# A change to a kernel

A Trainium2 kernel in raw Bass. Each change is traced through the code before it is run; then its result is given, and at the end why.

## The inputs

From the reference program:

~~~python
D_MODEL = 1024
BATCH = 1
SEQ = 256
DEPTH = 1
DEC_BATCH = 8
DEC_SEQ = 4
PAST_LEN = 2048
PAGE_SIZE = 128
CHUNK = 128
A_GROUPS = 8
A_WIDTH = D_MODEL
A_GROUP_DIM = A_WIDTH // A_GROUPS
CONV_CH = D_MODEL
CONV_WIDTH = 31
N_EXPERTS = 32
TOP_K = 4
D_EXPERT = D_MODEL
SWIGLU_LIMIT = 7.0
SWIGLU_ALPHA = 1.702
EXPERT_BLOCK = 128
EPS = 1e-5
PROJ_COLS = 2 * A_WIDTH + 2 * CONV_CH + 2 * D_MODEL
kernel_name = "gated_chunk_gmlp_conformer_moe_step"
_drawn_inputs = setup_inputs
def setup_inputs(seed: int = 0) -> dict:
    key = jax.random.key(seed)
    ks = iter(jax.random.split(key, 40))
    def nrm(shape, scale):
        return jax.random.normal(next(ks), shape, jnp.float32) * scale
    L, D, E, F = DEPTH, D_MODEL, N_EXPERTS, D_EXPERT
    return {
        "x_prompt": nrm((BATCH, SEQ, D), 1.0),
        "x_sample": nrm((DEC_BATCH, DEC_SEQ, D), 1.0),
        "cache_conv": nrm((L, DEC_BATCH, CONV_WIDTH - 1, CONV_CH), 0.5),
        "norm_mix_g": 1.0 + nrm((L, D), 0.02),
        "w_in": nrm((L, D, PROJ_COLS), D ** -0.5),
        "ln_v_g": 1.0 + nrm((L, A_WIDTH), 0.02),
        "ln_v_b": nrm((L, A_WIDTH), 0.02),
        "w_spatial": nrm((L, A_GROUPS, CHUNK, CHUNK), CHUNK ** -0.5),
        "b_spatial": 1.0 + nrm((L, A_GROUPS, CHUNK), 0.02),
        "w_branch_a": nrm((L, A_WIDTH, D), A_WIDTH ** -0.5),
        "conv_w": nrm((L, CONV_WIDTH, CONV_CH), CONV_WIDTH ** -0.5),
        "conv_b": nrm((L, CONV_CH), 0.02),
        "ln_conv_g": 1.0 + nrm((L, CONV_CH), 0.02),
        "ln_conv_b": nrm((L, CONV_CH), 0.02),
        "w_branch_b": nrm((L, CONV_CH, D), CONV_CH ** -0.5),
        "b_branch_b": nrm((L, D), 0.02),
        "b_gate_a": nrm((L, D), 0.02),
        "b_gate_b": nrm((L, D), 0.02),
        "w_out": nrm((L, D, D), D ** -0.5),
        "norm_ffn_g": 1.0 + nrm((L, D), 0.02),
        "w_router": nrm((L, D, E), D ** -0.5),
        "b_router": nrm((L, E), 0.01),
        "w_up": nrm((L, E, D, 2 * F), D ** -0.5),
        "b_up": nrm((L, E, 2 * F), 0.02),
        "w_down": nrm((L, E, F, D), F ** -0.5),
        "b_down": nrm((L, E, D), 0.02),
        "norm_final_g": 1.0 + nrm((D,), 0.02),
    }
def setup_inputs(seed=0):
    import zlib
    import numpy as np
    out = dict(_drawn_inputs(seed))
    spreads = {}
    factors = {'b_gate_a': 3.257, 'b_up': 5.465, 'b_down': 6.231, 'norm_final_g': 2.784}
    for name, (base, spread) in spreads.items():
        noise = np.random.default_rng([zlib.crc32(name.encode()), seed]).standard_normal(out[name].shape)
        drawn = base * np.exp(spread * noise) if base else spread * noise
        out[name] = __import__('jax').numpy.asarray(drawn.astype(out[name].dtype))
    for name, factor in factors.items():
        out[name] = (out[name] * factor).astype(out[name].dtype)
    return out
~~~

## The kernel

This version passes the check below. Parts that the changes do not touch are left out, as marked.

~~~python
import concourse.bass as bass
from concourse import mybir
from contextlib import ExitStack
F32 = mybir.dt.float32
I32 = mybir.dt.int32
ALU = mybir.AluOpType
ACT = mybir.ActivationFunctionType
AX = mybir.AxisListType
P = 128
D = 1024
KC = D // P
SEQ = 256
DB, DS = 8, 4
NS = DB * DS
T = SEQ + NS
NT = 3
ROWS = [P, P, NS]
W = 31
HIST = W - 1
SEG = HIST + DS
CB = HIST + SEQ + DB * SEG
G = 8
NE = 32
TOPK = 4
BLK = NE
QN = P // BLK
MAX_ROUNDS = -(-T // BLK)
MAX_ITEMS = NE + (T * TOPK) // BLK
COLUMN_MAX = MAX_ROUNDS * NE * NE - 1
FIXED = 2
SPREAD = 19
ROUND_BITS = 15 * NE
SLOTS = 12
SLOT = 2048
UP_SLOTS = 8
DOWN_SLOTS = SLOTS - UP_SLOTS
PARKED = 6
MIX_BLOCKS = 36
FILLS = MIX_BLOCKS // SLOTS
EPS = 1e-5
LIMIT = 7.0
ALPHA = 1.702
ABSENT = 4096.0
SENTINEL = 3.0e38
def token_slices(tt):
    return slice(tt * P, tt * P + ROWS[tt])
# ... lines 47 to 50 left out
        src = w_in[0, :, start:start + 256]
# ... lines 52 to 54 left out
        src = w_in[0, :, start:start + 256]
    elif n < 32:
        w = [w_b, w_a][(n - 24) // 4]
        src = w[0, :, (n % 4) * 256:(n % 4) * 256 + 256]
# ... lines 59 to 61 left out
def hybrid_layer(nc, a, out):
    with ExitStack() as ctx:
        def sb(name, shape, dt=F32):
            return ctx.enter_context(nc.sbuf_tensor(name, shape, dt))
        def sem(name):
            return ctx.enter_context(nc.semaphore(name))
        ring = sb("ring", [P, SLOTS, SLOT])
        xt = sb("xt", [P, 2, D])
        xq = sb("xq", [P, 256])
        stage = sb("stage", [P, NT, D])
# ... lines 72 to 74 left out
        ones = sb("ones", [P, P])
        below = sb("below", [P, P])
        slot_ids = sb("slot_ids", [P, MAX_ROUNDS * BLK + BLK])
# ... lines 78 to 84 left out
        WT = sb("WT", [P, G, P])
        WS = sb("WS", [NS, G, NS])
        bmask = sb("bmask", [NS, DB])
        same_row = sb("same_row", [P, QN, NS])
        below_q = sb("below_q", [NS, QN, NS])
        rep4 = sb("rep4", [DS, DB, DS])
        tmpc = sb("tmpc", [P, 2, T])
# ... lines 92 to 106 left out
        big = sb("big", [P, KC * CB])
        R1 = sb("R1", [P, KC * T])
        R2 = sb("R2", [P, KC * T])
        R3 = sb("R3", [P, KC * T])
        R4 = sb("R4", [P, KC * T])
        def view(t, c):
            return t[:, :].rearrange("p (c t) -> p c t", c=c)
# ... lines 114 to 132 left out
        def carve(region, n, rows=P):
            lo = pos[region]
            pos[region] = lo + n
            assert pos[region] <= regs[region].shape[1]
            return regs[region][0:rows, lo:lo + n]
# ... lines 138 to 149 left out
        mask = carve("prod", NT * NE).rearrange("p (t e) -> p t e", t=NT)
        gates = carve("prod", NT * NE).rearrange("p (t e) -> p t e", t=NT)
        rankm = carve("prod", NT * NE).rearrange("p (t e) -> p t e", t=NT)
        need = carve("prod", MAX_ROUNDS - 1, NE)
        key_row, less = (carve("prod", NE, NE) for _ in range(2))
        placed = carve("prod", 2 * NE, NE)
        key_col, rank, place, blocks = (carve("prod", 1, NE) for _ in range(4))
        ends, started, begins = (carve("prod", NE) for _ in range(3))
        item_place, item_expert, item_begin, item_column = (carve("prod", 1) for _ in range(4))
        parked = (big[:, 0:SLOT], big[:, SLOT:2 * SLOT], R1[:, 0:SLOT], R2[:, 0:SLOT], R4[:, 0:SLOT], R3[:, 0:SLOT])
        fing = spb[:].rearrange("p g i -> p (g i)")
        fingq = R3[:, SLOT:SLOT + 256]
        stageq = stage[:, 2, 0:256]
        banks = ctx.enter_context(nc.psum_tensor("banks", [P, 8, 512], F32))
        bank = [banks[:, i, :] for i in range(8)]
        UP, TB, XB, DN = bank[0:4]
        low, high = banks[:, 0:4, :], banks[:, 4:8, :]
        row_out = (high[:, :, 0:256], high[:, :, 256:512])
        tail_out = (high[:, :, 0:256], low[:, :, 0:256])
# ... lines 169 to 171 left out
        parked_full = [sem(f"parked_full{k}") for k in range(PARKED)]
# ... lines 173 to 177 left out
        stored, v_stored, st_stored = sem("stored"), sem("v_stored"), sem("st_stored")
# ... lines 179 to 202 left out
        row_mask, wr_scaled, counted = sem("row_mask"), sem("wr_scaled"), sem("counted")
# ... lines 204 to 209 left out
        logits_ready, shifted, exped, routed, first_selected = (
            sem(n) for n in ("logits_ready", "shifted", "exped", "routed", "first_selected"))
        rank_ready, gT_ready, items_known = sem("rank_ready"), sem("gT_ready"), sem("items_known")
# ... lines 213 to 223 left out
        dve_step, act_step = sem("dve_step"), sem("act_step")
        NORM_MIX, GATE_A, GATE_B, B_B, CONV_B, LNC_G, LNC_B, NORM_FFN = range(8)
        vec_names = ["norm_mix_g", "b_gate_a", "b_gate_b", "b_branch_b", "conv_b", "ln_conv_g",
                     "ln_conv_b", "norm_ffn_g"]
        def col(v, c):
            return cols[:, v, c:c + 1]
        def make_link(eng, s):
            n = [0]
            def link(ins, base=None):
                n[0] += 1
                ins.then_inc(s, 1)
                eng.wait_ge(s, n[0] if base is None else base + n[0])
            link.count = n
            return link
        def mix_block_used(n):
            if n < 8:
                return c_proj, 2 * n + 2
            if n < 24:
                return proj, 2 * (n - 8) + 2
            if n < 32:
                return (yb_ready, ya_ready)[(n - 24) // 4], 2 * (n % 4) + 2
            return mo_ready, 5
        dev_inv = prod[:].rearrange("p b t k -> p (b t k)")[:, 0:T]
        def root(dst, src, scale, done=rooted):
            nc.scalar.activation(dst, src, ACT.Sqrt, bias=eps_col[0:src.shape[0], :], scale=scale
                                 ).then_inc(done, 1)
        def load_root_table():
            nc.scalar.activation(ss[:, 15:16], eps_col[:], ACT.Sqrt, bias=eps_col[:], scale=1.0)
        def copy_v(act, c):
            b = bank[4 + c % 2]
            act.wait_ge(v_transposed, c + 1)
            nc.scalar.copy(stage[:, 0:2, c * P:(c + 1) * P], b[:, 0:2 * P].rearrange("p (t d) -> p t d", t=2)
                           ).then_inc(v_rows, 1)
            nc.scalar.copy(stage[0:NS, 2, c * P:(c + 1) * P], b[0:NS, 2 * P:3 * P]).then_inc(v_rows, 1)
        def add_output(dve, rows, tt):
            dst = xt[:, tt, :].rearrange("p (q n) -> p q n", q=QN)
            nc.vector.tensor_tensor(dst, dst, rows, ALU.add).then_inc(y_added, 1)
        def add_quarters(dve, rows):
            nc.vector.tensor_tensor(xq[:], xq[:], rows, ALU.add).then_inc(y_added, 1)
        def turn_v(pe, tr, c):
            if c == 0:
                pe.wait_ge(gate_sig, KC)
                pe.wait_ge(glu_ready, KC)
            pe.wait_ge(act_evac, c + 1)
            if c >= 2:
                pe.wait_ge(v_rows, 2 * (c - 1))
            for tt in range(NT):
                ins = tr(bank[4 + c % 2][0:ROWS[tt], tt * P:(tt + 1) * P], tmpc[:, c % 2, token_slices(tt)])
            ins.then_inc(v_transposed, 1)
        block = ctx.enter_context(nc.Block())
        @block.sync
        def _(sp):
            def load(dst, src, done):
                sp.dma_start(dst, src).then_inc(done, 16)
            def load_block(n):
                if n >= SLOTS:
                    sp.wait_ge(*mix_block_used(n - SLOTS))
                load(ring[:, n % SLOTS, :].rearrange("p (k n) -> p k n", k=KC if n < 32 else 2),
                     mix_block_source(n, a["w_in"], a["w_branch_a"], a["w_branch_b"], a["w_out"]),
                     slot_full[n % SLOTS])
            for tt in range(2):
                load(xt[:, tt, :], a["x_prompt"][0, tt * P:(tt + 1) * P, :], x_in[tt])
            load(xs_rows, a["x_sample"].rearrange("b t d -> (b t) d"), x_in[2])
            for v, name in enumerate(vec_names[4:8]):
                load(vecrows[(4 + v) * KC:(5 + v) * KC, :], a[name][0].rearrange("(c p) -> c p", p=P), vec_in)
            for n in range(4):
                load_block(n)
            cache = a["cache_conv"][0].rearrange("b h c -> (b h) c")
            for h in range(2):
                load(cache_rows[:, h, :], cache[h * 4 * HIST:(h + 1) * 4 * HIST, :], cache_in)
            load(cw_rows, a["conv_w"][0], cw_in)
            load(bup_rows, a["b_up"][0], bup_in)
            load(wsp, a["w_spatial"][0].rearrange("g i j -> i g j"), wsp_in)
            for n in range(4, 8):
                load_block(n)
            load(lnv_g, a["ln_v_g"].to_broadcast([P, D]), lnv_in)
            load(lnv_b, a["ln_v_b"].to_broadcast([P, D]), lnv_in)
            load(wr[:], a["w_router"][0].rearrange("(k p) e -> p k e", p=P), wr_in)
            load(br[:], a["b_router"].to_broadcast([P, NE]), wr_in)
            for n in range(8, SLOTS):
                load_block(n)
            for q in range(QN):
                load(xq[q * NS:(q + 1) * NS, :], a["x_sample"].rearrange("b t d -> (b t) d")[:, q * 256:(q + 1) * 256],
# ... lines 307 to 312 left out
            def load_slot(e, k):
                if k < UP_SLOTS:
                    src = a["w_up"][0, bass.ds(e, 1), k * P:(k + 1) * P, :].rearrange("e p n -> (e p) n")
                    dst = ring[:, k, :]
                else:
                    j = k - UP_SLOTS
                    src = a["w_down"][0, bass.ds(e, 1), j * 256:(j + 1) * 256, :].rearrange(
                        "e (p h) n -> p (e h n)", p=P)
                    dst = ring[:, k, :]
                sp.dma_start(dst, src).then_inc(slot_full[k], 16)
            def load_parked(e, k):
                src = a["w_up"][0, bass.ds(e, 1), k * P:(k + 1) * P, :].rearrange("e p n -> (e p) n")
                sp.dma_start(parked[k], src).then_inc(parked_full[k], 16)
            def release_parked(before):
                for k in range(PARKED):
                    sp.wait_ge(up_used, before * UP_SLOTS + (k + 1))
                    sp.sem_inc(released, 1)
            def load_up_rest(e, before):
                for k in range(PARKED, UP_SLOTS):
                    sp.wait_ge(up_used, before * UP_SLOTS + (k + 1))
                    load_slot(e, k)
            def load_down(e, before):
                for j in range(DOWN_SLOTS):
                    sp.wait_ge(down_used, before * DOWN_SLOTS + (j + 1))
                    load_slot(e, UP_SLOTS + j)
            def load_parked_again(place, after, ks):
                for k in ks:
                    sp.wait_ge(slot_full[k], place * 16 + 16 * FILLS)
                    load_parked(after, k)
            for k in range(UP_SLOTS):
                sp.wait_ge(*mix_block_used(MIX_BLOCKS - SLOTS + k))
                load_slot(0, k)
            sp.wait_ge(ya_evac, 2 * KC)
            for k in range(PARKED - 1):
                load_parked(1, k)
            for k in range(UP_SLOTS, SLOTS):
                sp.wait_ge(*mix_block_used(MIX_BLOCKS - SLOTS + k))
                load_slot(0, k)
            load_parked(1, PARKED - 1)
            sp.wait_ge(before_known, 1)
            with sp.Fori(1, NE - 1) as place:
                before = sp.value_load(items_before[0:1, bass.ds(place - 1, 1)], min_val=0, max_val=MAX_ITEMS)
                here = sp.value_load(order[0:1, bass.ds(place, 1)], min_val=0, max_val=NE - 1)
# ... lines 356 to 375 left out
            sp.wait_ge(old_rows_stored, 16)
            sp.wait_ge(v_stored, 16)
            sp.wait_ge(st_stored, 16 * (1 + DB))
        @block.gpsimd
        def _(pool):
            nc.gpsimd.memset(cprompt[:, :, 0:HIST], 0.0).then_inc(history_zero, 1)
            nc.gpsimd.memset(ident[:], 0.0).then_inc(const_step, 1)
            nc.gpsimd.memset(ones[:], 1.0).then_inc(const_step, 1)
            nc.gpsimd.memset(below[:], 1.0).then_inc(const_step, 1)
            nc.gpsimd.memset(mean_w[:], 1.0 / D).then_inc(const_step, 1)
            nc.gpsimd.memset(bmask[:], 1.0).then_inc(const_step, 1)
            nc.gpsimd.memset(eps_col[:], EPS).then_inc(const_ready, 1)
            nc.gpsimd.iota(slot_ids[:], [[1, MAX_ROUNDS * BLK + BLK]], base=0, channel_multiplier=0,
                           allow_small_or_imprecise_dtypes=True).then_inc(const_step, 1)
            nc.gpsimd.iota(item_ids[:], [[0, 1]], base=0, channel_multiplier=1,
                           allow_small_or_imprecise_dtypes=True).then_inc(const_step, 1)
            nc.gpsimd.iota(key_bias[:], [[1, NE]], base=0, channel_multiplier=0,
                           allow_small_or_imprecise_dtypes=True).then_inc(order_step, 1)
            nc.gpsimd.memset(movable[:], 1.0).then_inc(order_step, 1)
            nc.gpsimd.memset(first_place[:], float(FIXED)).then_inc(order_step, 1)
            pool.wait_ge(const_step, 7)
            nc.gpsimd.affine_select(out=ident[:], in_=ident[:], compare_op=ALU.not_equal, fill=1.0, base=0,
                                    pattern=[[-1, P]], channel_multiplier=1).then_inc(const_ready, 1)
            nc.gpsimd.affine_select(out=below[:], in_=below[:], compare_op=ALU.is_gt, fill=0.0, base=0,
                                    pattern=[[1, P]], channel_multiplier=-1).then_inc(const_ready, 1)
            nc.gpsimd.affine_select(out=bmask[:], in_=bmask[:], compare_op=ALU.is_ge, fill=0.0, base=0,
                                    pattern=[[-DS, DB]], channel_multiplier=1).then_inc(const_step, 1)
            pool.wait_ge(const_step, 8)
            nc.gpsimd.affine_select(out=bmask[:], in_=bmask[:], compare_op=ALU.is_ge, fill=0.0, base=DS - 1,
                                    pattern=[[DS, DB]], channel_multiplier=-1).then_inc(const_ready, 1)
            pool.wait_ge(order_step, 3)
            nc.gpsimd.memset(key_bias[:, 0:FIXED], SENTINEL).then_inc(order_const, 1)
            nc.gpsimd.memset(movable[0:FIXED, :], 0.0).then_inc(order_const, 1)
            nc.gpsimd.tensor_copy(first_place[0:FIXED, :], item_ids[0:FIXED, :]).then_inc(order_const, 1)
            for r in range(NE - FIXED):
                p = (SPREAD * r + NE - FIXED - 1) % (NE - FIXED)
                ins = nc.gpsimd.memset(rank_at[:, p:p + 1], float(r))
            ins.then_inc(order_const, 1)
            pool.wait_ge(glu_ready, KC)
            nc.gpsimd.tensor_copy(glu_tail[:].rearrange("p c (b t) -> p c b t", b=DB),
                                  csample[:, :, :, HIST:SEG]).then_inc(tail_packed, 1)
            for_rows = a["cache_conv"][0, :, DS:HIST, :]
            pool.dma_start(out["conv_state_sample"][0, :, 0:HIST - DS, :], for_rows
                           ).then_inc(old_rows_stored, 16)
            pool.wait_ge(small_copied, 3)
            nc.gpsimd.affine_select(out=WT[:], in_=WT[:], compare_op=ALU.is_ge, fill=0.0, base=0,
                                    pattern=[[0, G], [1, P]], channel_multiplier=-1).then_inc(wt_masked, 1)
            pool.wait_ge(wr_in, 32)
            pool.wait_ge(evac_early, 1)
            nc.gpsimd.tensor_tensor(wr[:], wr[:], cols[:, NORM_FFN, :].unsqueeze(2).to_broadcast([P, KC, NE]), ALU.mult
                                    ).then_inc(wr_scaled, 1)
            for c in range(KC):
                if c >= 1:
                    pool.wait_ge(prod_used, c)
                for t in range(DS):
                    nc.gpsimd.tensor_tensor(prod[:, :, t, :], csample[:, c, :, t:t + W],
                                            convw[:, c:c + 1, :].to_broadcast([P, DB, W]), ALU.mult
                                            ).then_inc(prod_ready, 1)
            for e in range(1, NE):
                for k in range(PARKED):
                    pool.wait_ge(parked_full[k], 16 * e)
                    pool.wait_ge(released, (e - 1) * PARKED + k + 1)
                    for h in range(4):
                        ins = nc.gpsimd.tensor_copy(ring[:, k, h * 512:(h + 1) * 512], parked[k][:, h * 512:(h + 1) * 512])
                    ins.then_inc(slot_full[k], 16)
        @block.scalar
        def _(act):
            for v, name in enumerate(vec_names[0:4]):
                act.dma_start(vecrows[v * KC:(v + 1) * KC, :], a[name][0].rearrange("(c p) -> c p", p=P)
                              ).then_inc(vec_in, 16)
            act.wait_ge(pads_zero, 1)
            nc.scalar.activation(ss[:, 15:16], ss[:, 14:15], ACT.Sqrt)
            act.wait_ge(const_ready, 4)
# ... lines 449 to 465 left out
            for n in range(4 * KC):
# ... lines 467 to 469 left out
                if kind == 0:
                    if c < 2:
                        act.wait_ge(glu_ready, KC - 1 + c)
                    else:
                        act.wait_ge(v_transposed, c - 1)
                    nc.scalar.activation(tmpc[:, c % 2, :], src, ACT.Gelu).then_inc(act_evac, 1)
                    if c >= 1:
                        copy_v(act, c - 1)
                elif kind == 1:
                    if c == 0:
                        copy_v(act, KC - 1)
                    if c == 0:
                        act.wait_ge(small_copied, 3)
                    nc.scalar.activation(uT[:, c, :], src, ACT.Gelu).then_inc(act_evac, 1)
                    if c == 0:
                        for h in range(2):
# ... lines 486 to 491 left out
                                           ).then_inc(st_ready, 1)
                        act.wait_ge(st_ready, 4)
                        act.dma_start(out["conv_state_prompt"][0, 0], st_rows[0:HIST, 0, :]).then_inc(st_stored, 16)
                        for b in range(DB):
                            act.dma_start(out["conv_state_sample"][0, b, HIST - DS:HIST, :],
                                          st_rows[b * DS:(b + 1) * DS, 1, :]).then_inc(st_stored, 16)
                elif kind == 2:
                    if c == 0:
                        act.wait_ge(st_stored, 16 * (1 + DB))
                    if c == 2:
                        act.wait_ge(v_stats, 1)
                        root(ss[:, 8:10], mv[:, 0:2, 1], 1.0)
                        root(ss[0:NS, 10:11], mv[0:NS, 2, 1:2], 1.0)
                    nc.scalar.activation(gaT[:, c, :], src, ACT.Sigmoid, bias=col(GATE_A, c)).then_inc(act_evac, 1)
                else:
                    if c == 0:
                        act.wait_ge(v_normed, NT)
                        act.wait_ge(centered, 1)
                        nc.scalar.activation(sq, conv, ACT.Square).then_inc(sq_ready, 1)
                    if c == 4:
                        act.wait_ge(var_ready, 1)
                        root(dev_inv, bank[5][:, 0:T], 1.0)
                    nc.scalar.activation(gbT[:, c, :], src, ACT.Sigmoid, bias=col(GATE_B, c)).then_inc(act_evac, 1)
            act.wait_ge(v_normed, NT)
            act.dma_start(out["chunk_v_sample"].rearrange("l b t d -> (l b t) d"), stage[0:NS, 2, :]
                          ).then_inc(v_stored, 16)
            act.wait_ge(conv_normed, 1)
            for c in range(KC):
# ... lines 520 to 522 left out
            def take_turned(tt, h):
                act.wait_ge(x2_transposed, 2 * tt + h + 1)
                nc.scalar.copy(hT[:, 4 * h:4 * h + 4, token_slices(tt)], bank[1 + h][:, :].rearrange("p (k t) -> p k t", k=4)
                               ).then_inc(h2T_ready, 1)
            def square_rows(tt):
                act.wait_ge(x2_ready, 2 * tt + 2)
                nc.scalar.activation(stage[:, tt, :], xt[:, tt, :], ACT.Square, accum_out=ss[:, tt:tt + 1]
                                     ).then_inc(squared2, 1)
                act.wait_ge(squared2, tt + 1)
                root(ss[:, 4 + tt:5 + tt], ss[:, tt:tt + 1], 1.0 / D, rooted2)
# ... lines 533 to 541 left out
            take_turned(1, 1)
            act.wait_ge(v_stored, 16)
            act.wait_ge(x2_ready, 5)
            nc.scalar.activation(stageq, xq[:], ACT.Square, accum_out=ss[:, 2:3]).then_inc(quarters_squared, 1)
# ... lines 546 to 557 left out
            def take_rows(i):
                act.wait_ge(gathered, i + 1)
                nc.scalar.copy(xg, XB[:, 0:256]).then_inc(rows_ready, 1)
            def take_raw(i):
                act.wait_ge(up_used, i * UP_SLOTS + UP_SLOTS)
                nc.scalar.copy(raw, UP[:, :]).then_inc(raw_ready, 1)
            def finish(i):
                act.wait_ge(g1_ready, i + 1)
                nc.scalar.activation(sg.rearrange("p (c t) -> p c t", c=4), lin.rearrange("p (c t) -> p c t", c=4)[:, :, 0:64],
                                     ACT.Sigmoid, scale=ALPHA).then_inc(sig_ready, 1)
                act.wait_ge(combT_turned, i + 1)
                nc.scalar.copy(combT, TB[:, 0:T]).then_inc(combT_ready, 1)
                act.wait_ge(down_used, i * DOWN_SLOTS + DOWN_SLOTS)
                nc.scalar.copy(out_sb, DN[:, 0:256]).then_inc(out_ready, 1)
# ... lines 572 to 595 left out
        def _(dve):
            link = make_link(dve, dve_step)
            V = nc.vector
# ... lines 599 to 636 left out
            def select(column):
                rank0 = column // NE & ROUND_BITS
                expert = column // NE & (NE - 1)
                for tt in range(NT):
                    ins = V.tensor_scalar(sel[:, tt, :], slot_ids[:, bass.ds(rank0, BLK)],
                                          rankm[:, tt, bass.ds(expert, 1)], None, ALU.is_equal)
                ins.then_inc(sel_ready, 1)
            def select_weighted(column):
                rank0 = column // NE & ROUND_BITS
                expert = column // NE & (NE - 1)
                for tt in range(NT):
                    ins = V.tensor_scalar(comb[:, tt], slot_ids[:, bass.ds(rank0, BLK)].unsqueeze(1).to_broadcast([P, QN, BLK]),
                                          rankm[:, tt, bass.ds(expert, 1)], gates[:, tt, bass.ds(expert, 1)],
                                          ALU.is_equal, ALU.mult)
                ins.then_inc(comb_ready, 1)
            def take_x(i):
                dve.wait_ge(rows_turned, i + 1)
                V.tensor_tensor(xT, XB[:, 256:512].rearrange("p (k t) -> p k t", k=KC),
                                cols[:, NORM_FFN, :].unsqueeze(2).to_broadcast([P, KC, BLK]), ALU.mult
                                ).then_inc(xT_ready, 1)
            def gate(c):
                dve.wait_ge(gate_sig, c + 1)
                val = bank[4 * (c // 2 % 2) + c % 2]
                V.tensor_tensor(cprompt[:, c, HIST:HIST + SEQ], val[:, 0:SEQ], tmpc[:, c % 2, 0:SEQ], ALU.mult)
                V.tensor_tensor(csample[:, c, :, HIST:SEG], val[:, SEQ:T].rearrange("p (b t) -> p b t", b=DB),
                                tmpc[:, c % 2, SEQ:T].rearrange("p (b t) -> p b t", b=DB), ALU.mult
                                ).then_inc(glu_ready, 1)
# ... lines 664 to 676 left out
            def convolve_sample(c):
                dve.wait_ge(prod_ready, DS * (c + 1))
                tail = conv[:, c, SEQ:T]
                V.tensor_reduce(tail, prod[:].rearrange("p b t k -> p (b t) k"), AX.X, ALU.add
                                ).then_inc(prod_used, 1)
                dve.wait_ge(prod_used, c + 1)
                V.tensor_scalar(tail, tail, col(CONV_B, c), None, ALU.add).then_inc(conv_done, 1)
# ... lines 684 to 761 left out
            def add_mixed(tt, h):
                dve.wait_ge(mo_ready, 2 * tt + h + 1)
                dst = xt[:, tt, h * 512:(h + 1) * 512]
                V.tensor_tensor(dst, dst, bank[4 + 2 * tt + h][:, :], ALU.add).then_inc(x2_ready, 1)
            def keep_rows(tt):
                dve.wait_ge(rooted2, tt + 1)
                col2 = ss[:, 4 + tt:5 + tt]
                V.reciprocal(col2, col2).then_inc(inverted2, 1)
                dve.wait_ge(inverted2, tt + 1)
                if tt < 2:
                    V.tensor_scalar(stage[:, tt, :], xt[:, tt, :], col2, None, ALU.mult).then_inc(rows_kept, 1)
            def route(tt):
                r = ROWS[tt]
                dve.wait_ge(logits_ready, tt + 1)
                link(V.scalar_tensor_tensor(lx[0:r, tt, 0:NE], bank[(4, 6, 5)[tt]][0:r, 0:NE], ss[0:r, 4 + tt:5 + tt],
                                            br[0:r], ALU.mult, ALU.add))
                link(V.max(top8[0:r, tt, :], lx[0:r, tt, 0:NE]))
                link(V.tensor_copy(want8[0:r, tt, 0:TOPK], top8[0:r, tt, 0:TOPK]))
                link(V.match_replace(lr[0:r, tt, :], want8[0:r, tt, :], lx[0:r, tt, :], -SENTINEL))
                link(V.tensor_tensor(mask[0:r, tt, :], lr[0:r, tt, 0:NE], lx[0:r, tt, 0:NE], ALU.not_equal))
                V.tensor_scalar(rankm[0:r, tt, :], mask[0:r, tt, :], ABSENT, -ABSENT, ALU.mult, ALU.add
                                ).then_inc(routed, 1)
            def select_first(tt):
                V.tensor_scalar(sel[:, tt, :], slot_ids[:, 0:BLK], rankm[:, tt, 0:1], None, ALU.is_equal
                                ).then_inc(first_selected, 1)
# ... lines 787 to 799 left out
            route(1)
            keep_rows(2)
            route(2)
            dve.wait_ge(rank_ready, 1)
            link(V.tensor_tensor(rankm[:, 0:2, :], rankm[:, 0:2, :], bank[7][:, 0:2 * NE].rearrange("p (t e) -> p t e", t=2),
                                 ALU.add))
            select_first(0)
            select_first(1)
            dve.wait_ge(rank_ready, 2)
            link(V.tensor_copy(rankm[:, 2, :], bank[5][:, NE:2 * NE]))
            select_first(2)
            V.tensor_tensor(gates[:], lx[:, :, 0:NE], top8[:, :, 0:1].to_broadcast([P, NT, NE]), ALU.subtract
                            ).then_inc(shifted, 1)
            dve.wait_ge(counted, 1)
            dve.wait_ge(order_const, 4)
            counts, count = DN[0:NE, 0:NE], DN[0:NE, NE:NE + 1]
            V.scalar_tensor_tensor(key_row, counts, float(NE), key_bias[:], ALU.mult, ALU.add)
            link(V.scalar_tensor_tensor(key_col, count, float(NE), item_ids[0:NE, :], ALU.mult, ALU.add))
            V.tensor_scalar(need, slot_ids[0:NE, BLK:MAX_ROUNDS * BLK:BLK], count, None, ALU.is_lt)
            link(V.tensor_scalar(less, key_row, key_col, None, ALU.is_lt))
            V.tensor_reduce(blocks, need, AX.X, ALU.add)
            link(V.tensor_reduce(rank, less, AX.X, ALU.add))
            link(V.scalar_tensor_tensor(less[:, 0:NE - FIXED], rank_at[:], rank, slot_ids[0:NE, 0:NE - FIXED],
                                        ALU.is_equal, ALU.mult))
            link(V.tensor_reduce(place, less[:, 0:NE - FIXED], AX.X, ALU.add))
# ... lines 825 to 832 left out
            V.tensor_scalar(n_bodies[:], ends[0:1, NE - 1:NE], 1.0, None, ALU.subtract)
            V.tensor_scalar(items_before[:], ends[0:1, :], 1.0, None, ALU.subtract).then_inc(before_known, 1)
            take_x(0)
            link(V.tensor_scalar(started, ends, item_ids[:, 0:1], None, ALU.is_le))
# ... lines 837 to 852 left out
            dve.wait_ge(list_turned, 1)
            V.tensor_copy(items[:], DN[0:1, 0:P]).then_inc(items_known, 1)
            dve.wait_ge(gates_kept, 1)
            for tt in range(NT):
# ... lines 857 to 866 left out
            def activate(i, column):
                dve.wait_ge(raw_turned, i + 1)
                bias = bupT[:, bass.ds(column // NE & (NE - 1), 1), :].rearrange("p e f -> p (e f)")
                V.tensor_tensor(lin.rearrange("p (f t) -> p f t", f=16), TB[:, :].rearrange("p (f t) -> p f t", f=16),
                                bias.unsqueeze(2).to_broadcast([P, 16, BLK]), ALU.add).then_inc(biased, 1)
                dve.wait_ge(biased, i + 1)
                V.tensor_scalar(lin3[:, :, 0:64], lin3[:, :, 0:64], LIMIT, None, ALU.min).then_inc(g1_ready, 1)
            def swish(i):
                V.tensor_scalar(lin3[:, :, 64:P], lin3[:, :, 64:P], LIMIT, -LIMIT, ALU.min, ALU.max).then_inc(u1_ready, 1)
                dve.wait_ge(g1_ready, i + 1)
                dve.wait_ge(sig_ready, i + 1)
                V.tensor_tensor(gs3, lin3[:, :, 0:64], sg3, ALU.mult).then_inc(gs_ready, 1)
                dve.wait_ge(u1_ready, i + 1)
                dve.wait_ge(gs_ready, i + 1)
                V.scalar_tensor_tensor(actT.rearrange("p c q t -> p c (q t)"), lin3[:, :, 64:P], 1.0, gs3, ALU.add, ALU.mult
                                       ).then_inc(act_ready, 1)
            def add_before(i, tt):
                dve.wait_ge(combined, i * NT + (tt + 1))
                add_output(dve, row_out[tt], tt) if tt < 2 else add_quarters(dve, DN[:, 256:512])
# ... lines 886 to 903 left out
            def scale_rows(tt):
                dve.wait_ge(rooted2, NT + 1 + tt)
                V.reciprocal(ss[:, 4 + tt:5 + tt], ss[:, 4 + tt:5 + tt]).then_inc(inverted3, 1)
                dve.wait_ge(inverted3, 1 + tt)
                dst, g = (xq[:], fingq) if tt == 2 else (xt[:, tt, :], fing)
                V.scalar_tensor_tensor(dst, dst, ss[:, 4 + tt:5 + tt], g, ALU.mult, ALU.mult).then_inc(y_ready, 1)
            dve.wait_ge(fing_in, 16 * (1 + QN))
            for tt in range(NT):
# ... lines 912 to 917 left out
        def _(pe):
            mm = nc.tensor.matmul
            def tr(dst, src):
                n = src.shape[0]
                return nc.tensor.transpose(dst, src, ident[0:n, 0:n])
# ... lines 923 to 930 left out
                pe.wait_ge(xs_ready, tt + 1)
                for c in range(KC):
                    if tt == 1 and c == KC - 1:
                        pe.wait_ge(evac_early, 1)
                    ins = tr(bank[c][:, tt * P:tt * P + r], stage[0:r, tt, c * P:(c + 1) * P])
                    if tt == 2:
                        ins.then_inc(x_transposed, 1)
            def keep_busy(n):
                for _ in range(n):
                    mm(TB[:, 0:NE], ones[:], below[:, 0:NE], start=True, stop=True)
            def sum_quarters(dst):
                mm(dst, same_row[:].rearrange("p q t -> p (q t)"), ss[:, 2:3], start=True, stop=True
                   ).then_inc(quarters_summed, 1)
            def gather():
                for tt in range(2):
                    gather_prompt(tt)
                gather_sample()
            def gather_prompt(tt):
                for q in range(QN):
                    mm(XB[q * BLK:(q + 1) * BLK, 0:256], sel[:, tt, :], stage[:, tt, q * 256:(q + 1) * 256],
                       start=tt == 0, stop=False)
            def gather_sample():
                for q in range(QN):
                    row = slice(q * NS, (q + 1) * NS)
                    ins = mm(XB[row, 0:256], sel[row, 2, :], stageq[row, :], start=False, stop=True)
                ins.then_inc(gathered, 1)
            def turn_rows(i):
                pe.wait_ge(rows_ready, i + 1)
                turned = XB[:, 256:512].rearrange("p (q h t) -> p h q t", q=QN, h=2)
                for h in range(2):
                    ins = tr(turned[:, h], xg[:, h * P:(h + 1) * P])
                ins.then_inc(rows_turned, 1)
            def combine(tt, rows):
                for q in range(QN):
                    ins = mm(rows[:, q, :],
                             combT[q * BLK:(q + 1) * BLK, tt * P:(tt + 1) * P],
                             out_sb[q * BLK:(q + 1) * BLK, :], start=True, stop=True)
                ins.then_inc(combined, 1)
            def combine_sample(dst):
                for q in range(QN):
                    row = slice(q * BLK, (q + 1) * BLK)
                    ins = mm(dst[row, :], combT[row, SEQ:T], out_sb[row, :], start=True, stop=True)
                ins.then_inc(combined, 1)
            def project(n, h, dst, src):
                w = ring[:, n % SLOTS, :].rearrange("p (k n) -> p k n", k=KC)
                if h == 0:
                    pe.wait_ge(slot_full[n % SLOTS], 16 * (n // SLOTS + 1))
                for k in range(KC):
                    if n == 0 and h == 0:
                        pe.wait_ge((hT_even, hT_odd)[k % 2], k // 2 + 1)
                    ins = mm(dst[:, 0:T], w[:, k, h * P:(h + 1) * P], src[:, k, :], start=k == 0, stop=k == KC - 1)
                return ins
# ... lines 983 to 1075 left out
            def wout(k):
                return ring[:, SLOTS - KC // 2 + k // 2, (k % 2) * D:(k % 2 + 1) * D]
            def mix_rows(tt, h):
                for k in range(KC):
                    if tt == 0 and h == 0:
                        pe.wait_ge(ya_evac, 2 * k + 2)
                        if k % 2 == 0:
                            pe.wait_ge(slot_full[SLOTS - KC // 2 + k // 2], 16 * FILLS)
                    ins = mm(bank[4 + 2 * tt + h][:, :], gaT[:, k, token_slices(tt)], wout(k)[:, h * 512:(h + 1) * 512],
                             start=k == 0, stop=k == KC - 1)
                ins.then_inc(mo_ready, 1)
            def mix_sample(ks):
                for k in ks:
                    for q in range(QN):
                        ins = mm(bank[0][q * NS:(q + 1) * NS, 0:256], gaT[:, k, SEQ:T], wout(k)[:, q * 256:(q + 1) * 256],
                                 start=k == 0, stop=k == KC - 1)
                return ins
            def turn_x2(tt, h):
                pe.wait_ge(x2_ready, 2 * tt + h + 1)
                if tt == 1:
                    pe.wait_ge(h2T_ready, h + 1)
                for k in range(4):
                    ins = tr(bank[1 + h][:, k * P:(k + 1) * P], xt[:, tt, h * 512 + k * P:h * 512 + (k + 1) * P])
                ins.then_inc(x2_transposed, 1)
            def logits(tt):
                for k in range(KC):
                    ins = mm(bank[(4, 6)[tt]][:, 0:NE], hT[:, k, token_slices(tt)], wr[:, k, :],
                             start=k == 0, stop=k == KC - 1)
                ins.then_inc(logits_ready, 1)
# ... lines 1105 to 1116 left out
            mix_sample(range(5, KC)).then_inc(mo_ready, 1)
            pe.wait_ge(h2T_ready, 4)
            logits(1)
            pe.wait_ge(x2_ready, 5)
            for h in range(2):
                ins = tr(bank[3][:, h * P:(h + 1) * P], xq[:, h * P:(h + 1) * P])
            ins.then_inc(x2_transposed, 1)
            pe.wait_ge(quarters_squared, 1)
            sum_quarters(bank[0][:, 256:257])
            keep_busy(3)
            pe.wait_ge(h2T_ready, 5)
            for k in range(KC):
                ins = mm(bank[5][0:NS, 0:NE], hT[:, k, SEQ:T], wr[:, k, :],
                         start=k == 0, stop=k == KC - 1)
            ins.then_inc(logits_ready, 1)
            keep_busy(3)
            pe.wait_ge(routed, 2)
            mm(bank[7][:, 0:NE], below[:], mask[:, 0, :], start=True, stop=True)
            mm(bank[7][:, NE:2 * NE], ones[:], mask[:, 0, :], start=True, stop=False)
            mm(bank[7][:, NE:2 * NE], below[:], mask[:, 1, :], start=False, stop=True).then_inc(rank_ready, 1)
            keep_busy(2)
            pe.wait_ge(routed, 3)
            for t2 in range(2):
                mm(bank[5][:, NE:2 * NE], ones[:], mask[:, t2, :], start=t2 == 0, stop=False)
            mm(bank[5][:, NE:2 * NE], below_q[:].rearrange("p q t -> p (q t)"), mask[0:NS, 2, :], start=False, stop=False)
            mm(bank[5][:, NE:2 * NE], same_row[0:NS].rearrange("p q t -> p (q t)"), rankm[0:NS, 2, :],
               start=False, stop=True).then_inc(rank_ready, 1)
            for t2 in range(2):
                mm(DN[:, 0:NE], ones[:], mask[:, t2, :], start=t2 == 0, stop=False)
            mm(DN[:, 0:NE], ones[0:NS, :], mask[0:NS, 2, :], start=False, stop=True)
            for t2 in range(2):
                mm(DN[0:NE, NE:NE + 1], mask[:, t2, :], ones[:, 0:1], start=t2 == 0, stop=False)
            mm(DN[0:NE, NE:NE + 1], mask[0:NS, 2, :], ones[0:NS, 0:1], start=False, stop=True).then_inc(counted, 1)
            for tt in range(2):
                pe.wait_ge(first_selected, tt + 1)
                pe.wait_ge(rows_kept, tt + 1)
                gather_prompt(tt)
            pe.wait_ge(first_selected, 3)
            pe.wait_ge(rows_kept, 3)
            gather_sample()
            pe.wait_ge(expert_placed, 1)
            mm(bank[6][:, 0:2 * NE], ones[0:NE, :], placed, start=True, stop=True).then_inc(order_summed, 1)
            keep_busy(3)
            turn_rows(0)
            keep_busy(3)
            def up(k, fills):
                pe.wait_ge(slot_full[k], fills)
                for g in range(4):
                    ins = mm(UP[g * BLK:(g + 1) * BLK, :], xT[:, k, :], ring[:, k, g * 512:(g + 1) * 512],
                             start=k == 0, stop=k == UP_SLOTS - 1)
                ins.then_inc(up_used, 1)
            def down(j, fills):
                pe.wait_ge(slot_full[UP_SLOTS + j], fills)
                for h in range(2):
                    f = 2 * j + h
                    for q in range(QN):
                        ins = mm(DN[q * BLK:(q + 1) * BLK, 0:256], actT[:, f % 4, f // 4, :],
                                 ring[:, UP_SLOTS + j, h * D + q * 256:h * D + (q + 1) * 256],
                                 start=f == 0, stop=f == KC - 1)
                ins.then_inc(down_used, 1)
            def turn_raw(i):
                pe.wait_ge(raw_ready, i + 1)
                pairs = raw.rearrange("t (b p h) -> t b h p", h=2, p=P)
                for c in range(4):
                    ins = tr(TB[:, c * P:(c + 1) * P], pairs[:, c // 2, c % 2])
                ins.then_inc(raw_turned, 1)
            def combine_before(i):
                pe.wait_ge(y_added, i * NT + 1)
                combine(1, row_out[1])
                combine_sample(DN[:, 256:512])
            def turn_weights(i):
                pe.wait_ge(comb_ready, i + 1)
                pe.wait_ge(biased, i + 1)
                for tt in range(NT):
                    r = ROWS[tt]
                    ins = tr(TB[:, tt * P:tt * P + r], comb[0:r, tt].rearrange("p q j -> p (q j)"))
                ins.then_inc(combT_turned, 1)
            pe.wait_ge(xT_ready, 1)
            for k in range(UP_SLOTS):
                up(k, 16 * (FILLS + 1))
                if k == 3:
                    pe.wait_ge(listed, 1)
                    tr(DN[0:1, 0:P], item_column).then_inc(list_turned, 1)
                if k == 5:
                    pe.wait_ge(gates_kept, 1)
# ... lines 1202 to 1255 left out
INPUTS = ["x_prompt", "x_sample", "cache_conv", "norm_mix_g", "w_in", "ln_v_g", "ln_v_b", "w_spatial", "b_spatial",
# ... lines 1257 to 1259 left out
OUTPUTS = {"y_prompt": (1, SEQ, D), "y_sample": (DB, DS, D), "conv_state_prompt": (1, 1, HIST, D),
           "conv_state_sample": (1, DB, HIST, D), "chunk_v_sample": (1, DB, DS, D)}
def kernel(**inputs):
# ... lines 1263 to 1267 left out
    for name in INPUTS:
        x = np.ascontiguousarray(inputs[name])
        arrays[f"in_{name}"] = x
        a[name] = nc.dram_tensor(f"in_{name}", x.shape, F32, kind="ExternalInput").ap()
    for name, shape in OUTPUTS.items():
        out[name] = nc.dram_tensor(f"out_{name}", shape, F32, kind="ExternalOutput").ap()
# ... lines 1274 to 1277 left out
~~~

## The check

Each version is built for the chip and then run in the instruction-level simulator with its race detector on. The run must end, and the outputs must be finite and agree with the reference within bounds. A version can fail by a data race, a semaphore race, a deadlock, NaN or inf, wrong values, a read of memory that it has not written, or a refusal by the build. The simulator fills memory that was never written with NaN and refuses most reads of bytes that still belong to an earlier tile. The race detector takes semaphore waits and drains, with what follows from them, as order. Queue order serves between TensorE's matmuls and transposes, except in the row-tile case below; on another engine it does not order a compute instruction's write after an earlier compute instruction's read, whatever the distance. It also counts as data races, when nothing orders them, two engines on one PSUM bank and 32-partition quadrant, reads included; two matmuls from different row tiles of one tiling mode into one bank and quadrant; and two Pool instructions in which different Q7 cores both read or both write the same 16 partitions, the cores being counted from each operand's start partition. A wait on an engine's compute instruction covers its earlier compute instructions. Most reads of SBUF or PSUM bytes last written under another tensor's name are refused, padding included.

## Change 1, to the kernel above

~~~diff
--- before.py
+++ after.py
@@ -34,7 +34,7 @@
 SLOT = 2048
 UP_SLOTS = 8
 DOWN_SLOTS = SLOTS - UP_SLOTS
-PARKED = 6
+PARKED = 7
 MIX_BLOCKS = 36
 FILLS = MIX_BLOCKS // SLOTS
 EPS = 1e-5
@@ -156,7 +156,14 @@
         key_col, rank, place, blocks = (carve("prod", 1, NE) for _ in range(4))
         ends, started, begins = (carve("prod", NE) for _ in range(3))
         item_place, item_expert, item_begin, item_column = (carve("prod", 1) for _ in range(4))
-        parked = (big[:, 0:SLOT], big[:, SLOT:2 * SLOT], R1[:, 0:SLOT], R2[:, 0:SLOT], R4[:, 0:SLOT], R3[:, 0:SLOT])
+        parked = (big[:, 0:SLOT], big[:, SLOT:2 * SLOT], R1[:, 0:SLOT], R2[:, 0:SLOT], R4[:, 0:SLOT], None, R3[:, 0:SLOT])
+        scattered = (stage[:, 2, 256:1024], tmpc[:].rearrange("p h t -> p (h t)")[:, 0:512], R1[:, SLOT:SLOT + 256],
+                     R2[:, SLOT:SLOT + 256], R4[:, SLOT:SLOT + 256])
+        def parked_pieces(k):
+            if parked[k] is not None:
+                return [(parked[k][:, h * 512:(h + 1) * 512], h * 512, 512) for h in range(4)]
+            starts = (0, 768, 1280, 1536, 1792)
+            return [(s, lo, s.shape[1]) for s, lo in zip(scattered, starts)]
         fing = spb[:].rearrange("p g i -> p (g i)")
         fingq = R3[:, SLOT:SLOT + 256]
         stageq = stage[:, 2, 0:256]
@@ -286,7 +293,7 @@
             load(xs_rows, a["x_sample"].rearrange("b t d -> (b t) d"), x_in[2])
             for v, name in enumerate(vec_names[4:8]):
                 load(vecrows[(4 + v) * KC:(5 + v) * KC, :], a[name][0].rearrange("(c p) -> c p", p=P), vec_in)
-            for n in range(4):
+            for n in range(2):
                 load_block(n)
             cache = a["cache_conv"][0].rearrange("b h c -> (b h) c")
             for h in range(2):
@@ -294,7 +301,7 @@
             load(cw_rows, a["conv_w"][0], cw_in)
             load(bup_rows, a["b_up"][0], bup_in)
             load(wsp, a["w_spatial"][0].rearrange("g i j -> i g j"), wsp_in)
-            for n in range(4, 8):
+            for n in range(2, 8):
                 load_block(n)
             load(lnv_g, a["ln_v_g"].to_broadcast([P, D]), lnv_in)
             load(lnv_b, a["ln_v_b"].to_broadcast([P, D]), lnv_in)
@@ -322,7 +329,11 @@
                 sp.dma_start(dst, src).then_inc(slot_full[k], 16)
             def load_parked(e, k):
                 src = a["w_up"][0, bass.ds(e, 1), k * P:(k + 1) * P, :].rearrange("e p n -> (e p) n")
-                sp.dma_start(parked[k], src).then_inc(parked_full[k], 16)
+                if parked[k] is not None:
+                    sp.dma_start(parked[k], src).then_inc(parked_full[k], 16)
+                else:
+                    for dst, lo, n in parked_pieces(k):
+                        sp.dma_start(dst, src[:, lo:lo + n]).then_inc(parked_full[k], 16)
             def release_parked(before):
                 for k in range(PARKED):
                     sp.wait_ge(up_used, before * UP_SLOTS + (k + 1))
@@ -343,6 +354,7 @@
                 sp.wait_ge(*mix_block_used(MIX_BLOCKS - SLOTS + k))
                 load_slot(0, k)
             sp.wait_ge(ya_evac, 2 * KC)
+            sp.wait_ge(v_stored, 16)
             for k in range(PARKED - 1):
                 load_parked(1, k)
             for k in range(UP_SLOTS, SLOTS):
@@ -433,10 +445,10 @@
                                             ).then_inc(prod_ready, 1)
             for e in range(1, NE):
                 for k in range(PARKED):
-                    pool.wait_ge(parked_full[k], 16 * e)
+                    pool.wait_ge(parked_full[k], 16 * e * (1 if parked[k] is not None else len(scattered)))
                     pool.wait_ge(released, (e - 1) * PARKED + k + 1)
-                    for h in range(4):
-                        ins = nc.gpsimd.tensor_copy(ring[:, k, h * 512:(h + 1) * 512], parked[k][:, h * 512:(h + 1) * 512])
+                    for piece, lo, n in parked_pieces(k):
+                        ins = nc.gpsimd.tensor_copy(ring[:, k, lo:lo + n], piece)
                     ins.then_inc(slot_full[k], 16)
         @block.scalar
         def _(act):
@@ -498,7 +510,7 @@
                 elif kind == 2:
                     if c == 0:
                         act.wait_ge(st_stored, 16 * (1 + DB))
-                    if c == 2:
+                    if c == 4:
                         act.wait_ge(v_stats, 1)
                         root(ss[:, 8:10], mv[:, 0:2, 1], 1.0)
                         root(ss[0:NS, 10:11], mv[0:NS, 2, 1:2], 1.0)
@@ -806,13 +818,13 @@
             select_first(0)
             select_first(1)
             dve.wait_ge(rank_ready, 2)
-            link(V.tensor_copy(rankm[:, 2, :], bank[5][:, NE:2 * NE]))
+            link(V.tensor_copy(rankm[:, 2, :], bank[4][:, NE:2 * NE]))
             select_first(2)
             V.tensor_tensor(gates[:], lx[:, :, 0:NE], top8[:, :, 0:1].to_broadcast([P, NT, NE]), ALU.subtract
                             ).then_inc(shifted, 1)
             dve.wait_ge(counted, 1)
             dve.wait_ge(order_const, 4)
-            counts, count = DN[0:NE, 0:NE], DN[0:NE, NE:NE + 1]
+            counts, count = bank[4][0:NE, 2 * NE:3 * NE], DN[0:NE, 0:1]
             V.scalar_tensor_tensor(key_row, counts, float(NE), key_bias[:], ALU.mult, ALU.add)
             link(V.scalar_tensor_tensor(key_col, count, float(NE), item_ids[0:NE, :], ALU.mult, ALU.add))
             V.tensor_scalar(need, slot_ids[0:NE, BLK:MAX_ROUNDS * BLK:BLK], count, None, ALU.is_lt)
@@ -937,7 +949,7 @@
                         ins.then_inc(x_transposed, 1)
             def keep_busy(n):
                 for _ in range(n):
-                    mm(TB[:, 0:NE], ones[:], below[:, 0:NE], start=True, stop=True)
+                    mm(TB[:, 0:256], ones[:], slot_ids[:, 0:256], start=True, stop=True)
             def sum_quarters(dst):
                 mm(dst, same_row[:].rearrange("p q t -> p (q t)"), ss[:, 2:3], start=True, stop=True
                    ).then_inc(quarters_summed, 1)
@@ -1123,30 +1135,28 @@
             ins.then_inc(x2_transposed, 1)
             pe.wait_ge(quarters_squared, 1)
             sum_quarters(bank[0][:, 256:257])
-            keep_busy(3)
+            keep_busy(2)
             pe.wait_ge(h2T_ready, 5)
             for k in range(KC):
                 ins = mm(bank[5][0:NS, 0:NE], hT[:, k, SEQ:T], wr[:, k, :],
                          start=k == 0, stop=k == KC - 1)
             ins.then_inc(logits_ready, 1)
-            keep_busy(3)
+            keep_busy(2)
             pe.wait_ge(routed, 2)
             mm(bank[7][:, 0:NE], below[:], mask[:, 0, :], start=True, stop=True)
             mm(bank[7][:, NE:2 * NE], ones[:], mask[:, 0, :], start=True, stop=False)
             mm(bank[7][:, NE:2 * NE], below[:], mask[:, 1, :], start=False, stop=True).then_inc(rank_ready, 1)
-            keep_busy(2)
+            for t2 in range(2):
+                mm(bank[4][:, NE:3 * NE].rearrange("p (r e) -> p r e", r=2), ones[:],
+                   mask[:, t2:t2 + 1, :].to_broadcast([P, 2, NE]), start=t2 == 0, stop=False)
+            for t2 in range(2):
+                mm(DN[0:NE, 0:1], mask[:, t2, :], ones[:, 0:1], start=t2 == 0, stop=False)
             pe.wait_ge(routed, 3)
-            for t2 in range(2):
-                mm(bank[5][:, NE:2 * NE], ones[:], mask[:, t2, :], start=t2 == 0, stop=False)
-            mm(bank[5][:, NE:2 * NE], below_q[:].rearrange("p q t -> p (q t)"), mask[0:NS, 2, :], start=False, stop=False)
-            mm(bank[5][:, NE:2 * NE], same_row[0:NS].rearrange("p q t -> p (q t)"), rankm[0:NS, 2, :],
-               start=False, stop=True).then_inc(rank_ready, 1)
-            for t2 in range(2):
-                mm(DN[:, 0:NE], ones[:], mask[:, t2, :], start=t2 == 0, stop=False)
-            mm(DN[:, 0:NE], ones[0:NS, :], mask[0:NS, 2, :], start=False, stop=True)
-            for t2 in range(2):
-                mm(DN[0:NE, NE:NE + 1], mask[:, t2, :], ones[:, 0:1], start=t2 == 0, stop=False)
-            mm(DN[0:NE, NE:NE + 1], mask[0:NS, 2, :], ones[0:NS, 0:1], start=False, stop=True).then_inc(counted, 1)
+            mm(bank[4][:, NE:2 * NE], below_q[:].rearrange("p q t -> p (q t)"), mask[0:NS, 2, :], start=False, stop=False)
+            mm(bank[4][:, NE:2 * NE], same_row[0:NS].rearrange("p q t -> p (q t)"), rankm[0:NS, 2, :],
+               start=False, stop=False)
+            mm(bank[4][:, 2 * NE:3 * NE], ones[0:NS, :], mask[0:NS, 2, :], start=False, stop=True).then_inc(rank_ready, 1)
+            mm(DN[0:NE, 0:1], mask[0:NS, 2, :], ones[0:NS, 0:1], start=False, stop=True).then_inc(counted, 1)
             for tt in range(2):
                 pe.wait_ge(first_selected, tt + 1)
                 pe.wait_ge(rows_kept, tt + 1)
@@ -1156,9 +1166,9 @@
             gather_sample()
             pe.wait_ge(expert_placed, 1)
             mm(bank[6][:, 0:2 * NE], ones[0:NE, :], placed, start=True, stop=True).then_inc(order_summed, 1)
-            keep_busy(3)
+            keep_busy(2)
             turn_rows(0)
-            keep_busy(3)
+            keep_busy(2)
             def up(k, fills):
                 pe.wait_ge(slot_full[k], fills)
                 for g in range(4):
~~~

### Trace

1. Hunks, in order.
 - `PARKED` goes 6 → 7.
 - `parked` gets `None` at index 5, R3 moves to index 6, and `scattered` and `parked_pieces` appear (stage, tmpc, R1, R2, R4).
 - The SP load order of mix blocks 2 and 3 changes.
 - `load_parked` issues five DMAs for k=5.
 - SP gains a wait on `v_stored`.
 - Pool waits and copies per piece.
 - The v root on ACT moves from c==2 to c==4.
 - DVE reads the sample rank from bank 4, `counts` from bank 4 and `count` from `DN[0:NE, 0:1]`.
 - `keep_busy` writes 256 columns from `slot_ids`, and its call counts change.
 - The PE rank and count matmuls move to bank 4 and an earlier DN, partly before `routed` 3.

2. Piece geometry. The widths are 768 + 512 + 256 + 256 + 256 = 2048 = SLOT, and the starts 0, 768, 1280, 1536, 1792 match their running sum. T = 288, so R1, R2 and R4 hold 8·288 = 2304 columns and `SLOT:SLOT + 256` ends exactly at 2304. tmpc holds 576, of which 512 are taken. stage row 2 gives 256:1024, disjoint from `stageq` at 0:256. `fingq` is in R3's tail, which is not taken. Nothing runs out of bounds.

3. Do R1, R2 or R4 tails, or tmpc, have another tenant during the expert phase? The `carve` regions and some views are in lines left out, so their tenants cannot be listed. No printed line places anything there after the branches: the printed tmpc uses are the Gelu and GLU stages and `turn_v`. This remains an unseen risk, not a finding.

4. First overwrite of these pieces. SP issues k=0..5 after `sp.wait_ge(ya_evac, 2 * KC)` and the new `sp.wait_ge(v_stored, 16)`. stage row 2 is read by the ACT-issued `chunk_v_sample` DMA, whose completion is `v_stored` = 16; that closes the DMA read. Printed readers of tmpc (gate on DVE, transposes on PE) precede the branch products and their evacuation. ACT's later `stageq` square writes columns 0:256 only, and `square_rows` is printed with `stage[:, tt, :]`, the sample having its own statement into `stageq`. Could the new wait deadlock? ACT issues that DMA after `v_normed`, before the branch evacuations, and depends on nothing SP issues afterwards. It cannot.

5. Semaphores of the parked path. For k=5, each load adds 5·16 = 80, and Pool waits `16 * e * len(scattered)`: 80 at e=1, 1200 at e=15, 2480 at e=31. Reaching 80·e needs every increment of all five DMAs, since the next group is issued only after `sp.wait_ge(slot_full[k], ...)` in `load_parked_again`. Its call lines are left out. The Trainium skill's DMA page warns that two in-flight DMAs sharing a semaphore can satisfy a partial count; here the wait is for the full total of all of them, so the warning does not apply. For k=6 the wait is 16·e.

6. Release counts. `release_parked` adds seven per place; Pool waits `(e - 1) * PARKED + k + 1`: 1..7 at e=1, 99..105 at e=15, 211..217 at e=31. `load_up_rest` now covers only k=7. So after the first expert slot 6 is filled once per expert, by Pool instead of SP, and `ins.then_inc(slot_full[k], 16)` keeps the 16 per fill. The last copy of five carries the increment, which covers the earlier copies on that engine. Each copy reads and writes the same partitions, so each Q7 core keeps its own 16. R3 at index 6 is still loaded by `load_parked(1, PARKED - 1)`, after the `mo_ready` waits.

7. Load order. Blocks 2 and 3 have no wait for n < SLOTS, and each slot still gets one increment of 16; PE waits per slot. No count changes.

8. ACT root. `rooted` still rises in the same sequence, because no other root stands between c==2 and c==4 of kind 2. Does kind 2, c=2 or 3, need the normalised v? Its sigmoid uses `src` and `col(GATE_A, c)` only; `v_normed` is first waited on in kind 3, later. The root still precedes that.

9. `keep_busy`. `slot_ids` has 9·32 + 32 = 320 columns, so 0:256 fits. It is written by Pool's iota ahead of the `affine_select` that finishes `ident`, so PE's dependence on `ident` covers it. The output is 256 columns of bank 1, below 512. Does ACT read bank 1 meanwhile? `take_turned(1, 0)` reads it, and PE passed `pe.wait_ge(h2T_ready, 4)` before the first call. The old narrow write touched the same bank and quadrants.

10. Bank 4 after `routed` 2. logits(0) sat in columns 0:32 and route(0) read them before route(1); `routed` = 2 implies both finished. DVE may be in route(2) on bank 5 or reading rank in bank 7, different banks. `add_mixed` reads of bank 4 precede the routing. No collision.

11. Accumulation in bank 4. The t2=0 matmul has start and writes columns 32:96 through a [P, 2, 32] output, with the mask broadcast by step 0 in a free dimension; 64 columns fit one bank. It clears the bank's bits and sets those of 32:96. t2=1 adds. Then `below_q` and `same_row` add to 32:64, and `ones[0:NS]` adds to 64:96. No other start reaches bank 4 in between. So 32:64 holds the former rank sum and 64:96 the former counts. The rank columns end on stop=False, but the last matmul of these sums in bank 4 has stop=True; the PSUM page of the Trainium skill says last_mm has no observable effect on hardware, and that hardware allows a synchronised read of a partial sum. `rank_ready` sits on the later matmul, and matmuls complete in program order.

12. DN. `DN[0:NE, 0:1]` starts after `routed` 2, where previously all of DN waited for `routed` 3. Bank 3 held the turned sample rows, read by DVE; PE passed `pe.wait_ge(h2T_ready, 5)` earlier, before the sample logits. The group is open across bank 4 work only, so no start clears it. The final `mask[0:NS, 2, :]` matmul follows `routed` 3 and raises `counted`. Its 32-row operand starts at partition 0, and the group's earlier matmuls have 128-row operands, another tiling mode, so none of them comes from another row tile of its mode.

13. DVE readers. The rank copy waits `rank_ready` 2. `counts` is read after `counted` 1, which comes later on PE. `key_row` has one PSUM tensor and one SBUF tensor; `key_col` likewise; `need` takes `count` as a pointer scalar. PE's next DN write, `tr(DN[0:1, 0:P], item_column)`, waits `listed`, downstream of these reads; bank 4's next printed use as `row_out` comes with the combines, behind further DVE results. `rankm[0:NS, 2, :]` is read by PE before DVE overwrites it, by `rank_ready` 2.

14. Weighing. No printed line yields a race, a wrong sum or an unmet wait. The riskiest new access is the k=5 DMA set into stage, tmpc and the three tails; `sp.wait_ge(v_stored, 16)` with `ya_evac` closes its earlier readers. What remains is a later tenant in lines left out. The forecast is that the version will pass.

Verdict before the run: it passes the check (chance of passing: 79 in 100).

### Result

The version passed the check. It also gave the right result on a Trainium2 chip.

## Why change 1 passed

A near version failed with a data race:

~~~text
PsumBankConflict: PSUM bank conflict (core 0): DVE READ(banks) and the earlier PE WRITE(banks) both use PSUM bank 5, partitions 0-31, and nothing orders them: the earlier instruction is PE instruction #775 and engine DVE is only synchronized with PE instructions through #768.
Prior Instruction I-4324 :  PE Matmult out=[dt.float32@banks_set+2592:[[4096, 128], [1, 64]]] in=[dt.float32@prod_set+320:[[992, 128], [0, 2], [1, 32]], dt.float32@ones_set:[[128, 128], [1, 128]]] start_tensor_calc=False stop_tensor_calc=False tile_size=(128, 128) tile_position=(0, 0) 
[cut]
~~~

From that version to this one:

~~~diff
--- before.py
+++ after.py
@@ -819,5 +819,5 @@
             select_first(1)
             dve.wait_ge(rank_ready, 2)
-            link(V.tensor_copy(rankm[:, 2, :], bank[5][:, NE:2 * NE]))
+            link(V.tensor_copy(rankm[:, 2, :], bank[4][:, NE:2 * NE]))
             select_first(2)
             V.tensor_tensor(gates[:], lx[:, :, 0:NE], top8[:, :, 0:1].to_broadcast([P, NT, NE]), ALU.subtract
@@ -825,5 +825,5 @@
             dve.wait_ge(counted, 1)
             dve.wait_ge(order_const, 4)
-            counts, count = bank[5][0:NE, 2 * NE:3 * NE], DN[0:NE, 0:1]
+            counts, count = bank[4][0:NE, 2 * NE:3 * NE], DN[0:NE, 0:1]
             V.scalar_tensor_tensor(key_row, counts, float(NE), key_bias[:], ALU.mult, ALU.add)
             link(V.scalar_tensor_tensor(key_col, count, float(NE), item_ids[0:NE, :], ALU.mult, ALU.add))
@@ -1148,13 +1148,13 @@
             mm(bank[7][:, NE:2 * NE], below[:], mask[:, 1, :], start=False, stop=True).then_inc(rank_ready, 1)
             for t2 in range(2):
-                mm(bank[5][:, NE:3 * NE].rearrange("p (r e) -> p r e", r=2), ones[:],
+                mm(bank[4][:, NE:3 * NE].rearrange("p (r e) -> p r e", r=2), ones[:],
                    mask[:, t2:t2 + 1, :].to_broadcast([P, 2, NE]), start=t2 == 0, stop=False)
             for t2 in range(2):
                 mm(DN[0:NE, 0:1], mask[:, t2, :], ones[:, 0:1], start=t2 == 0, stop=False)
             pe.wait_ge(routed, 3)
-            mm(bank[5][:, NE:2 * NE], below_q[:].rearrange("p q t -> p (q t)"), mask[0:NS, 2, :], start=False, stop=False)
-            mm(bank[5][:, NE:2 * NE], same_row[0:NS].rearrange("p q t -> p (q t)"), rankm[0:NS, 2, :],
+            mm(bank[4][:, NE:2 * NE], below_q[:].rearrange("p q t -> p (q t)"), mask[0:NS, 2, :], start=False, stop=False)
+            mm(bank[4][:, NE:2 * NE], same_row[0:NS].rearrange("p q t -> p (q t)"), rankm[0:NS, 2, :],
                start=False, stop=False)
-            mm(bank[5][:, 2 * NE:3 * NE], ones[0:NS, :], mask[0:NS, 2, :], start=False, stop=True).then_inc(rank_ready, 1)
+            mm(bank[4][:, 2 * NE:3 * NE], ones[0:NS, :], mask[0:NS, 2, :], start=False, stop=True).then_inc(rank_ready, 1)
             mm(DN[0:NE, 0:1], mask[0:NS, 2, :], ones[0:NS, 0:1], start=False, stop=True).then_inc(counted, 1)
             for tt in range(2):
~~~

The change starts the shared rank-and-count sums early: the matmuls of `mask[:, t2:t2 + 1, :].to_broadcast([P, 2, NE])` now issue before `pe.wait_ge(routed, 3)`. At that point PE has only passed `pe.wait_ge(routed, 2)`, so DVE may still be in `route(2)`, which reads the sample logits from `bank[(4, 6, 5)[tt]]`, that is bank 5.

The near version put the early sums in bank 5. Its message names exactly that meeting: a DVE read and PE instruction #775 with output `[[4096, 128], [1, 64]]`, both on bank 5, partitions 0-31, with DVE synchronized with PE only through #768. That the DVE read is the logits read in `route(2)` is likely; the cut message does not print it. Different columns do not help, since the check counts a conflict per bank and 32-partition quadrant, a rule the PSUM page also states for the chip.

The passing version aims the sums at `bank[4][:, NE:3 * NE]`. Bank 4's logits were read by `route(0)`, which `routed` 2 covers, and DVE reads the new columns only after `rank_ready` 2 or `counted` 1. The old kernel could use bank 5 because every write of the sums followed `pe.wait_ge(routed, 3)`.

The trace in hindsight. Step 10 decided it: `routed` 2 frees bank 4 while `route(2)` may still read bank 5.

Step 12 is right that DN is bank 3, by `UP, TB, XB, DN = bank[0:4]`, and that the old count sums in DN all waited for `routed` 3; the line its safety needs, DVE's evacuation of bank 3 under `h2T_ready` 5, is in lines left out.

Step 3 and step 4 rested on left-out lines for the tenants of tmpc and the tails; the simulator pass settles that no race or wrong value arises there in the simulator. The chip run gave the right result.

To carry over. When matmuls are moved ahead of a wait, check which PSUM bank and quadrant another engine may still be reading at the earlier wait, whatever columns it reads.
